# A change to a kernel

A Trainium2 kernel in Tile. Each change is traced through the code before it is run; then its result is given, and at the end why.

## The inputs

From the reference program:

~~~python
D_MODEL = 1024
BATCH = 1
SEQ = 256
DEPTH = 1
N_MIXERS = 3
N_MEM = 256
MIX_WIDTH = (3 * D_MODEL) // 4
XATTN_HEADS = 4
XATTN_WIDTH = D_MODEL - MIX_WIDTH
XATTN_HEAD_DIM = XATTN_WIDTH // XATTN_HEADS
CAT_WIDTH = MIX_WIDTH + XATTN_WIDTH
S5_GROUP = 16
S5_GROUPS = MIX_WIDTH // S5_GROUP
S5_STATE = 64
S5_DT_MIN = 1e-3
S5_DT_MAX = 1e-1
S5_IN = MIX_WIDTH
ML_HEADS = 4
ML_QK = MIX_WIDTH // 2
ML_DQK = ML_QK // ML_HEADS
ML_DV = MIX_WIDTH // ML_HEADS
ML_CONV = 4
ML_CHUNK = 64
ML_IN = 2 * ML_QK + 2 * MIX_WIDTH + 2 * ML_HEADS
RET_HEADS = 4
RET_QK = MIX_WIDTH // 2
RET_DQK = RET_QK // RET_HEADS
RET_DV = MIX_WIDTH // RET_HEADS
RET_CHUNK = 128
RET_IN = 2 * RET_QK + 2 * MIX_WIDTH
ROPE_BASE = 10000.0
N_EXPERTS = 32
TOP_K = 4
D_EXPERT = D_MODEL
SWIGLU_LIMIT = 7.0
SWIGLU_ALPHA = 1.702
MOE_BLOCK = 256
DEEPNORM_ALPHA = (2.0 * DEPTH) ** 0.25
DEEPNORM_BETA = (8.0 * DEPTH) ** -0.25
LN_EPS = 1e-5
kernel_name = 'hybrid_s5_mlstm_retention_moe_deepnorm'
~~~

The reference program's inputs, by name, type and shape:

~~~text
x: float32 [1, 256, 1024]
mem: float32 [1, 256, 1024]
positions: int32 [1, 256]
mem_w_k: float32 [1024, 256]
mem_w_v: float32 [1024, 256]
l0_w_in: float32 [1024, 1024]
l0_s5_a_re: float32 [48, 64]
l0_s5_a_im: float32 [48, 64]
l0_s5_log_dt: float32 [48]
l0_s5_b_re: float32 [48, 64, 16]
l0_s5_b_im: float32 [48, 64, 16]
l0_s5_c_re: float32 [48, 16, 64]
l0_s5_c_im: float32 [48, 16, 64]
l0_s5_d: float32 [768]
l0_s5_w_glu: float32 [768, 768]
l0_s5_b_glu: float32 [768]
l1_w_in: float32 [1024, 2568]
l1_ml_conv_q: float32 [4, 384]
l1_ml_conv_k: float32 [4, 384]
l1_ml_b_i: float32 [4]
l1_ml_b_f: float32 [4]
l1_ml_norm_g: float32 [768]
l2_w_in: float32 [1024, 2560]
l2_ret_norm_g: float32 [768]
l3_w_in: float32 [1024, 1024]
l3_s5_a_re: float32 [48, 64]
l3_s5_a_im: float32 [48, 64]
l3_s5_log_dt: float32 [48]
l3_s5_b_re: float32 [48, 64, 16]
l3_s5_b_im: float32 [48, 64, 16]
l3_s5_c_re: float32 [48, 16, 64]
l3_s5_c_im: float32 [48, 16, 64]
l3_s5_d: float32 [768]
l3_s5_w_glu: float32 [768, 768]
l3_s5_b_glu: float32 [768]
w_out: float32 [1, 1024, 1024]
ln1_g: float32 [1, 1024]
ln1_b: float32 [1, 1024]
ln2_g: float32 [1, 1024]
ln2_b: float32 [1, 1024]
router_w: float32 [1, 1024, 32]
router_b: float32 [1, 32]
exp_w_gu: float32 [1, 32, 1024, 2048]
exp_b_gu: float32 [1, 32, 2048]
exp_w_down: float32 [1, 32, 1024, 1024]
exp_b_down: float32 [1, 32, 1024]
~~~

## The kernel

This version passes the check below. Parts that the changes do not touch are left out, as marked.

~~~python
import math
from contextlib import ExitStack
import concourse.bass as bass
import concourse.tile as tile
from concourse import mybir
from concourse.masks import make_identity
from concourse._compat import with_exitstack
F32 = mybir.dt.float32
I32 = mybir.dt.int32
U32 = mybir.dt.uint32
AF = mybir.ActivationFunctionType
ALU = mybir.AluOpType
AX = mybir.AxisListType
P = 128
D = 1024
NT = 256
KT = D // P
MIX = 768
NG, NS, NH = 48, 64, 16
Q, NC = 8, 32
NE = 32
CAP = 64
ALPHA = 2.0 ** 0.25
LN_EPS = 1e-5
MISS = 8192.0
NBIG = 22
# ... lines 27 to 32 left out
RND = 12582912.0
# ... lines 34 to 64 left out
    dbg=lambda name, ap: None,
):
    nc = tc.nc
    V, S, PE, G, SP = nc.vector, nc.scalar, nc.tensor, nc.gpsimd, nc.sync
    keep = ctx.enter_context(tc.tile_pool(name="keep", bufs=1))
    big = ctx.enter_context(tc.tile_pool(name="big", bufs=NBIG))
    psum = ctx.enter_context(tc.tile_pool(name="psum", bufs=8, space=bass.MemoryType.PSUM))
    dram = ctx.enter_context(tc.tile_pool(name="dram", bufs=1, space=bass.MemoryType.DRAM))
    pre = ExitStack()
    prep = pre.enter_context(tc.tile_pool(name="pre", bufs=1))
    def big_tile(name):
        return big.tile([P, 2048], F32, tag="big", name=name)
    def bank(name):
        return psum.tile([P, 512], F32, tag="ps", name=name)
    def small(name, shape=(P, NG), dt=F32):
        return prep.tile(list(shape), dt, tag=name, name=name)
    def keep_t(name, shape, dt=F32):
        return keep.tile(list(shape), dt, tag=name, name=name)
    last_of = {}
    def pin(ins):
        key = (ins.ins.engine, id(nc.cur_bb.bb))
        if key in last_of:
            tc.add_manual_dep(
                ins.ins, last_of[key],
                mybir.DependencyInfo(mybir.DependencyClass.NoSync, mybir.DependencyReason.DATA), reason="order",
            )
        last_of[key] = ins.ins.name
        return ins
    class Ordered:
        def __init__(self, eng):
            self.eng = eng
        def __getattr__(self, name):
            f = getattr(self.eng, name)
            return f if name == "dma_start" else lambda *a, **k: pin(f(*a, **k))
    S = Ordered(S)
    V = Ordered(V)
    def mm(o, lhsT, rhs, start, stop, shared=False):
        pin(PE.matmul(o, lhsT, rhs, start=start, stop=stop, skip_group_check=shared))
    def tr(o, in_, idn=None):
        pin(PE.transpose(o, in_, ident if idn is None else idn))
    def tt(o, x0, x1, op, eng=None):
        return (eng or V).tensor_tensor(out=o, in0=x0, in1=x1, op=op)
    def ts(o, x0, s1, op0, s2=None, op1=ALU.bypass, eng=None):
        return (eng or V).tensor_scalar(out=o, in0=x0, scalar1=s1, scalar2=s2, op0=op0, op1=op1)
    def stt(o, x0, s, x1, op0, op1):
        return V.scalar_tensor_tensor(out=o, in0=x0, scalar=s, in1=x1, op0=op0, op1=op1)
    ones = keep_t("ones", (P, P))
    V.memset(ones, 1.0)
    ident = keep_t("ident", (P, P))
    make_identity(nc, ident)
    def busy(n):
        ps = bank("busy") if n else None
        for _ in range(n):
            mm(ps[:, 0:P], ones, ones, True, True)
# ... lines 119 to 128 left out
    x_sb = big_tile("x_sb").rearrange("p (i d) -> p i d", i=2)
# ... lines 130 to 164 left out
    for hf, eng in ((0, V.tensor_copy), (1, S.copy)):
# ... lines 166 to 184 left out
    dbg("@xT", None)
    def transposed(name, src):
        t = big_tile(name).rearrange("p (k n) -> p k n", k=KT)
        for i in range(2):
            for k4 in range(2):
                ps = bank(f"{name}{i}{k4}")
                for k in range(4):
                    kt = 4 * k4 + k
                    tr(ps[:, P * k : P * k + P], src[:, i, kt * P : (kt + 1) * P])
                S.copy(t[:, 4 * k4 : 4 * k4 + 4, i * P : (i + 1) * P], ps.rearrange("p (k n) -> p k n", k=4))
        return t
# ... lines 196 to 214 left out
    def together(*chains):
        chains = list(chains)
        while chains:
            chains = [c for c in chains if next(c, chains) is not chains]
    dt, mag, tmp = small("dt"), small("mag"), small("tmp")
    den, num, co_re, co_im = small("den"), small("num"), small("co_re"), small("co_im")
    def denominator():
        yield tt(den, lam_re, lam_re, ALU.mult)
        yield tt(tmp, lam_im, lam_im, ALU.mult)
        yield tt(den, den, tmp, ALU.add)
        yield V.reciprocal(den, den)
    together(dve_exp(dt, par[:, 2, :], "ea"), denominator())
    ang, kf, r1, r2, sgn = small("ang"), small("kf"), small("r1"), small("r2"), small("sgn")
    sn, cs, kh, dl = small("sn"), small("cs"), small("kh"), small("dl")
    def series(o, coef, last):
        yield ts(o, r2, coef[-1], ALU.mult)
        for ck in coef[-2:0:-1]:
            yield stt(o, o, ck, r2, ALU.add, ALU.mult)
        yield stt(o, o, coef[0], last, ALU.add, ALU.mult)
# ... lines 234 to 244 left out
        for _ in range(6):
# ... lines 246 to 252 left out
    def sign():
        for _ in range(3):
            yield
        yield ts(kh, kf, 0.5, ALU.mult, RND, ALU.add)
        yield ts(kh, kh, RND, ALU.subtract, -2.0, ALU.mult)
        yield tt(kh, kh, kf, ALU.add)
        yield tt(kh, kh, kh, ALU.mult)
        yield ts(sgn, kh, -2.0, ALU.mult, 1.0, ALU.add)
    def magnitude():
        yield tt(dl, dt, lam_re, ALU.mult)
        yield from dve_exp(mag, dl, "eb")
    together(angle(), sign(), magnitude())
    def cmul(o_re, o_im, x_re, x_im, y_re, y_im, t1, t2):
        tt(t1, x_re, y_re, ALU.mult)
        tt(t2, x_im, y_im, ALU.mult)
        tt(o_re, t1, t2, ALU.subtract)
        tt(t1, x_re, y_im, ALU.mult)
        tt(t2, x_im, y_re, ALU.mult)
        tt(o_im, t1, t2, ALU.add)
# ... lines 272 to 286 left out
    for n in (1, 2, 4):
        top = [apw[:, k, n : n + 1, :].to_broadcast([P, n, NG]) for k in range(2)]
        cmul(
            apw[:, 0, n + 1 : 2 * n + 1, :], apw[:, 1, n + 1 : 2 * n + 1, :],
            apw[:, 0, 1 : n + 1, :], apw[:, 1, 1 : n + 1, :], top[0], top[1], t1[:, 0:n, :], t2[:, 0:n, :],
        )
    tab = [bank("tab0")[:, 0 : (Q + 1) * NG], bank("tab1")[:, 0 : (Q + 1) * NG]]
    S.copy(tab[0], apw[:, 0].rearrange("p k g -> p (k g)"))
    S.mul(tab[1], apw[:, 1].rearrange("p k g -> p (k g)"), sga)
    tab = [t.rearrange("p (k g) -> p g k", g=NG) for t in tab]
    ca, cb = mats(
        "cab", lambda h: rawc[:, h].rearrange("g q p -> g (q p)"),
        lambda o, v: S.mul(o, v, sgc), lambda o, v, pq: S.mul(o, v, sgc[pq]),
    )
    ca_pad = pad[1]
    G.memset(ca_pad[:, 768:784], 0.0)
    bbt = big_tile("bbt")
    bba, bbb = (bbt[:, 768 * k : 768 * k + 768].rearrange("p (g h) -> p g h", h=NH) for k in range(2))
    tt(bba, ba, co_re.unsqueeze(2).to_broadcast([P, NG, NH]), ALU.mult)
    tt(ba, bb_, co_im.unsqueeze(2).to_broadcast([P, NG, NH]), ALU.mult)
    tt(bba, bba, ba, ALU.add)
    for q in range(2):
        S.copy(bbb[64 * q : 64 * q + 64], bba[64 - 64 * q : P - 64 * q])
    dbg("apw", apw)
    dbg("@M1A", None)
    ptmp = [big_tile(f"ptmp{k}") for k in range(2)]
    def power(name, j, k0, m):
        gs = slice(16 * j, 16 * j + 16)
        o = big_tile(name)
        for dst, mat, tb in ((o, m[0], tab[0]), (ptmp[j % 2], m[1], tab[1])):
            tt(
                dst.rearrange("p (g k h) -> p g k h", g=16, k=Q),
                mat[:, gs, :].unsqueeze(2).to_broadcast([P, 16, Q, NH]),
                tb[:, gs, k0 : k0 + Q].unsqueeze(3).to_broadcast([P, 16, Q, NH]), ALU.mult,
            )
        tt(o, o, ptmp[j % 2], ALU.add, G)
        return [o[:, P * g : P * g + P] for g in range(16)]
    m1p = sum((power(f"m1p{j}", j, 0, (bba, bbb)) for j in range(3)), [])
    dbg("@LD", None)
# ... lines 326 to 331 left out
    for kt in range(KT):
        for q in range(6):
            mm(
                ups[q // 2][:, NT * (q % 2) : NT * (q % 2) + NT], win[kt][:, P * q : P * q + P], xT[:, kt, :],
                kt == 0 and q % 2 == 0, kt == KT - 1, True,
            )
    ut = big_tile("ut")[:, 0:1536].rearrange("p (q s c) -> p q s c", q=6, s=Q)
    for b in range(3):
        S.copy(
            ut[:, 2 * b : 2 * b + 2].rearrange("p q s c -> p q c s"),
            ups[b].rearrange("p (q c s) -> p q c s", q=2, s=Q),
        )
    ud = dram.tile([MIX, NT], F32, tag="ud", name="ud")
# ... lines 345 to 354 left out
    def proj(name, o, lhs_of, rhs_of):
        ps = bank(name)
        for q in range(2):
            for kt in range(KT):
                mm(ps[:, NT * q : NT * q + NT], lhs_of(q, kt), rhs_of(q, kt), kt == 0, kt == KT - 1)
        S.copy(o, ps.rearrange("p (q n) -> p q n", q=2))
    proj("qps", xqT, lambda q, kt: win[kt][:, MIX + P * q : MIX + P * q + P], lambda q, kt: xT[:, kt, :])
    dbg("@M1B", None)
    m1t = []
    for j in range(3):
        t = big_tile(f"m1t{j}")
        for g4 in range(4):
            ps = bank(f"m1tp{j}{g4}")
            for n in range(4):
                tr(ps[:, P * n : P * n + P], m1p[16 * j + 4 * g4 + n])
            S.copy(t[:, 512 * g4 : 512 * g4 + 512], ps)
        m1t += [t[:, P * g : P * g + P] for g in range(16)]
    dbg("@W", None)
# ... lines 373 to 376 left out
    for a in range(2):
        pa = slice(64 * a, 64 * a + 64)
        for o, src in ((cv[pa, 0], cs), (cv[pa, 1], sn), (mv_[pa], mag)):
            G.tensor_copy(o, src[pa].rearrange("p (r a) -> p a r", a=2)[:, a])
    e_, f_ = small("e_", (P, 2, 24)), small("f_", (P, 2, 24))
    r8 = small("r8", (P, 24, NC))
# ... lines 383 to 388 left out
    def cmul4(o_re, o_im, x_re, x_im, y_re, y_im, t):
        yield tt(t[0], x_re, y_re, ALU.mult)
        yield tt(t[1], x_im, y_im, ALU.mult)
        yield tt(t[2], x_re, y_im, ALU.mult)
        yield tt(t[3], x_im, y_re, ALU.mult)
        yield tt(o_re, t[0], t[1], ALU.subtract)
        yield tt(o_im, t[2], t[3], ALU.add)
    def sq(o, i_):
        return cmul4(o[:, 0], o[:, 1], i_[:, 0], i_[:, 1], i_[:, 0], i_[:, 1], s4)
    for o, i_ in ((e_, cv), (f_, e_), (e_, f_)):
        together(sq(o, i_))
# ... lines 400 to 402 left out
    while n < NC:
        b_ = [cur[:, q].unsqueeze(2).to_broadcast([P, 24, n]) for q in range(2)]
        together(
            cmul4(
                wre[:, :, n : 2 * n], wim[:, :, n : 2 * n], wre[:, :, 0:n], wim[:, :, 0:n], b_[0], b_[1],
                [u[:, :, 0:n] for u in us],
            ),
            sq(nxt, cur) if 2 * n < NC else iter(()),
        )
        n, cur, nxt = 2 * n, nxt, cur
    for _ in range(3):
        tt(mv_, mv_, mv_, ALU.mult)
    G.tensor_copy(r8, mv_.unsqueeze(2).to_broadcast([P, 24, NC]))
    G.memset(r8[:, :, 0], 0.0)
    dbg("@K", None)
# ... lines 418 to 421 left out
    for b in range(3):
        ps = bank(f"kb{b}")
        for l in range(4):
            for j in range(4):
                g = 12 * j + 4 * b + l
                mm(
                    ps[32 * j : 32 * j + 32, P * l : P * l + P], ca_pad[:, NH * g : NH * g + 2 * NH], m1p[g],
                    l == 0, True, True,
                )
        S.copy(kr[:, b, :], ps)
    for b in range(3):
        ps = bank(f"kc{b}")
        for l in range(4):
            tr(ps[:, P * l : P * l + P], kr[:, b, P * l : P * l + P])
        S.copy(
            k_sb.rearrange("p (j l) h -> p l j h", j=4)[:, 4 * b : 4 * b + 4],
            ps.rearrange("p (l j h) -> p l j h", l=4, j=4)[:, :, :, 0:NH],
# ... lines 439 to 441 left out
    kd = dram.tile([48, row], F32, tag="kd", name="kd")
    SP.dma_start(kd[:, 0 : 7 * 256].rearrange("r (k n) -> r k n", k=7), zt.unsqueeze(1).to_broadcast([48, 7, 256]))
    tj = []
    for j in range(3):
# ... lines 446 to 453 left out
        SP.dma_start(t, bass.AP(tensor=kj.tensor, offset=kj.offset, ap=[[256, Q], [row, NH], [1, 2048]]))
# ... lines 455 to 458 left out
    dbg("@KM", None)
    proj("kps", kT, lambda q, kt: wk[:, kt, P * q : P * q + P], lambda q, kt: memT[:, kt, :])
    wr = keep_t("wr", (P, KT, NE))
    SP.dma_start(wr, router_w[0].rearrange("(k p) n -> p k n", p=P))
    bgu = keep_t("bgu", (2 * NE, D))
    for b in range(2):
        SP.dma_start(bgu[NE * b : NE * b + NE, :], b_gu[0, :, D * b : D * b + D])
    dbg("@SM", None)
    scores = []
    for i in range(2):
        sc = [bank(f"sc{i}{e}") for e in range(2)]
        for h2 in range(2):
            for e in range(2):
                pe = slice(64 * e, 64 * e + 64)
                mm(
                    sc[e][:, NT * h2 : NT * h2 + NT], xqT[pe, h2, i * P : (i + 1) * P], kT[pe, h2, :],
                    True, True, True,
                )
        scores.append(sc)
    dbg("@SIN", None)
    s_in = big_tile("s_in")[:, 0:1536].rearrange("p (l n) -> p l n", l=6)
    for r2 in range(3):
        ps = bank(f"sip{r2}")
        for rr in range(2):
            for a in range(2):
                for j in range(4):
                    gl = 2 * (2 * r2 + rr) + a
                    mm(
                        ps[32 * j : 32 * j + 32, 256 * rr : 256 * rr + 256]
                        .rearrange("p (q a s) -> p a q s", q=2, a=2)[:, a],
                        u_sb[:, 12 * j + gl, :], m1t[12 * j + gl].rearrange("p (q s) -> p q s", q=2),
                        rr == 0 and a == 0, True, True,
                    )
        S.copy(s_in[:, 2 * r2 : 2 * r2 + 2, :], ps.rearrange("p (l n) -> p l n", l=2))
    svt = big_tile("sv")
    sv = [svt[:, 768 * q : 768 * q + 768] for q in range(2)]
    for q in range(2):
        dst = sv[q].rearrange("p (j l c) -> p l j c", j=4, l=6)
        for l0, l1 in ((0, 4), (4, 6)):
            ps = bank(f"stp{q}{l0}")
            for n in range(l1 - l0):
                tr(ps[:, P * n : P * n + P], s_in[:, l0 + n, P * q : P * q + P])
            S.copy(dst[:, l0:l1], ps[:, 0 : P * (l1 - l0)].rearrange("p (l j c) -> p l j c", j=4, c=NC))
    dbg("@M2A", None)
    m2 = sum((power(f"m2{j}", j, 1, (ca, cb)) for j in range(3)), [])
    dbg("@SMb", None)
    prob = big_tile("prob").rearrange("p (i h m) -> p i h m", i=2, h=4)
    for i, sc in enumerate(scores):
        mx, sm = small(f"mx{i}", (P, 4)), small(f"sm{i}", (P, 4))
        for e in range(2):
# ... lines 509 to 513 left out
        for hd in range(4):
            S.activation(
                prob[:, i, hd, :], sc[hd % 2][:, NT * (hd // 2) : NT * (hd // 2) + NT], AF.Exp,
                bias=mx[:, hd : hd + 1], scale=0.125, accum_out=sm[:, hd : hd + 1],
            )
        V.reciprocal(sm, sm)
# ... lines 520 to 527 left out
    r8f = r8.rearrange("p r c -> p (r c)")
    for o, x0, x1, op in ((g_re, s_re, s_im, ALU.add), (g_im, s_im, s_re, ALU.subtract)):
        tt(ta, x0, w_re, ALU.mult)
        tt(tb, x1, w_im, ALU.mult)
        tt(ta, ta, tb, op)
        V.tensor_tensor_scan(out=o, data0=r8f, data1=ta, initial=0.0, op0=ALU.mult, op1=ALU.add)
# ... lines 534 to 536 left out
    def load_wo(k2):
        t = big_tile(f"wo{k2}").rearrange("p (k n) -> p k n", k=2)
        if k2 == 3:
            SP.dma_start(t, w_out[0, MIX:D, :].rearrange("(k p) n -> p k n", p=P))
        elif k2 < 2:
            SP.dma_start(t, ov[0:P, 2 * k2 : 2 * k2 + 2, :])
        else:
            op = ov[P:192].rearrange("r (q e) n -> e r q n", e=2)
            for e in range(2):
                SP.dma_start(t[64 * e : 64 * e + 64], op[e])
        return [t[:, 0, :], t[:, 1, :]]
    wo += load_wo(3)
    dbg("@SC2", None)
# ... lines 550 to 552 left out
    def most(t):
        return t.rearrange("p (r c) -> p r c", c=NC)[:, :, 0 : NC - 1]
    for q, y0, y1, op in ((0, w_re, w_im, ALU.subtract), (1, w_im, w_re, ALU.add)):
        tt(most(ta), most(g_re), most(y0), ALU.mult)
        tt(most(tb), most(g_im), most(y1), ALU.mult)
        for a in range(2):
            pa = slice(64 * a, 64 * a + 64)
            tt(xv[64 * q : 64 * q + 64, a, :, 1:NC], most(ta)[pa], most(tb)[pa], op)
    dbg("@VM", None)
    proj("vmp", vm, lambda q, kt: memT[:, kt, P * q : P * q + P], lambda q, kt: wv[:, kt, :])
    dbg("@LGL", None)
    wgl = []
    gv = w_glu.rearrange("(j r) n -> r j n", r=192)
    for k2 in range(3):
        t = big_tile(f"wgl{k2}")[:, 0:1536].rearrange("p (k n) -> p k n", k=2)
        if k2 < 2:
            SP.dma_start(t, gv[0:P, 2 * k2 : 2 * k2 + 2, :])
        else:
            gp = gv[P:192].rearrange("r (q e) n -> e r q n", e=2)
            for e in range(2):
# ... lines 573 to 577 left out
    for i in range(2):
        for m in range(2):
            ps = bank(f"pTp{i}{m}")
            for hd in range(4):
                tr(ps[:, P * hd : P * hd + P], prob[:, i, hd, m * P : (m + 1) * P])
            S.copy(pT[:, m, :, i * P : (i + 1) * P], ps.rearrange("p (h n) -> p h n", h=4))
    pv = bank("pv")
    for h2 in range(2):
        for m in range(2):
            for e in range(2):
                hd = 2 * h2 + e
                mm(
                    pv[64 * e : 64 * e + 64, NT * h2 : NT * h2 + NT], vm[:, m, 64 * hd : 64 * hd + 64],
                    pT[:, m, hd, :], m == 0 and h2 == 0, m == 1, True,
                )
    S.copy(ymem, pv.rearrange("p (q n) -> p q n", q=2))
    for k2 in range(3):
        wo += load_wo(k2)
# ... lines 596 to 598 left out
    def out_mem(i):
        for hf in range(2):
            for q in range(2):
                mm(yp[i][hf], cat[q][:, i * P : (i + 1) * P], wo[q][:, 512 * hf : 512 * hf + 512], q == 0, False)
    out_mem(1)
    dbg("@Yt", None)
    yb = [bank(f"yb{b}") for b in range(3)]
    def y_out(gl, j):
        return yb[gl // 4][32 * j : 32 * j + 32, P * (gl % 4) : P * (gl % 4) + P]
    for gl in range(12):
        for j in range(4):
            mm(
                y_out(gl, j).rearrange("p (t h) -> p t h", h=NH), u_sb[:, 12 * j + gl, :], tj[12 * j + gl],
                gl % 4 == 0, False, True,
            )
    dbg("@Yx", None)
    for gl in range(12):
        for j in range(4):
            mm(
                y_out(gl, j), xs[:, 12 * j + gl, :], m2[12 * j + gl],
                False, True, True,
            )
    dbg("@GEL", None)
# ... lines 622 to 633 left out
    for t4 in range(2):
        ts_ = slice(4 * t4, 4 * t4 + 4)
        ps = bank(f"yTa{t4}")
        for t in range(4):
            tr(ps[:, P * t : P * t + P], yg[:, 4 * t4 + t, 0:8, :].rearrange("p g h -> p (g h)"))
        (S.copy if t4 else V.tensor_copy)(yT_v[:, ts_, 0:4, :], ps.rearrange("p (t q c) -> p t q c", t=4, q=4))
    for t4 in range(2):
        ts_ = slice(4 * t4, 4 * t4 + 4)
        ps = bank(f"yTb{t4}")
        for t in range(4):
            tr(ps[0:64, P * t : P * t + P], yg[:, 4 * t4 + t, 8:12, :].rearrange("p g h -> p (g h)"))
        for e, eng in ((0, V.tensor_copy), (1, S.copy)):
            eng(
                yT_v[64 * e : 64 * e + 64, ts_, 4:6, :],
                ps[0:64, :].rearrange("p (t q e c) -> p e t q c", t=4, q=2, e=2)[:, e],
            )
    bgp = bank("bgp")
    tr(bgp[:, 0:6], bg6, ident[0:6, 0:6])
    bglu = small("bglu", (P, 6))
    V.tensor_copy(bglu, bgp[:, 0:6])
    tr(bgp[:, 8:24], gl16, ident[0:16, 0:16])
    gcol, wg, rb2 = small("gcol", (P, 16)), keep_t("wg", (P, KT, NE)), keep_t("rb2", (1, NE))
    V.tensor_copy(gcol, bgp[:, 8:24])
    tt(wg, wr, gcol[:, 0:KT].unsqueeze(2).to_broadcast([P, KT, NE]), ALU.mult, G)
    rbp = bank("rbp")
    for kt in range(KT):
        mm(rbp[0:1, 0:NE], gcol[:, KT + kt : KT + kt + 1], wr[:, kt, :], kt == 0, False)
    mm(rbp[0:1, 0:NE], ones[0:1, 0:1], rb, False, True)
    V.tensor_copy(rb2, rbp[0:1, 0:NE])
    ymT = big_tile("ymT")[:, 0:1536].rearrange("p (q n) -> p q n", q=6)
    for mq in range(6):
        ps = bank(f"zp{mq}")
        for kq in range(6):
            if mq < 4:
                mm(ps[:, 0:NT], wgl[kq][:, 192 * mq : 192 * mq + P], yT[:, kq, :], kq == 0, kq == 5)
                continue
            for e in range(2):
                c0 = 192 * (2 * (mq - 4) + e) + P
                mm(ps[64 * e : 64 * e + 64, 0:NT], wgl[kq][:, c0 : c0 + 64], yT[:, kq, :], kq == 0, kq == 5, True)
        S.activation(sgm[:, mq % 2, :], ps[:, 0:NT], AF.Sigmoid, bias=bglu[:, mq : mq + 1], scale=1.0)
        tt(ymT[:, mq, :], yT[:, mq, :], sgm[:, mq % 2, :], ALU.mult)
    dbg("ymT", ymT)
    dbg("@OUT", None)
    x_sb = big_tile("x2").rearrange("p (i d) -> p i d", i=2)
    for i in (1, 0):
        SP.dma_start(x_sb[:, i, :], x[0, i * P : (i + 1) * P, :])
    gb = big_tile("gb").rearrange("p (r n) -> p r n", r=2)
    def spread(o, src):
        for r in range(2):
            for hf in range(2):
                ps = bank(f"{o.name}{r}{hf}")
                mm(ps, ident[0:2, r : r + 1].to_broadcast([2, P]), src[:, 512 * hf : 512 * hf + 512], True, True)
                S.copy(o[:, r, 512 * hf : 512 * hf + 512], ps)
    for r, src in enumerate((ln1_g, ln1_b)):
        SP.dma_start(gb[:, r, :], src.rearrange("o n -> (o n)").partition_broadcast(P))
    def norm_stats(pre_, hf, n):
        st = keep_t(f"st{n}", (P, 2, 6)) if hf == 0 else norm_of[n]
        norm_of[n] = st
        V.bn_stats(st[:, hf, :], pre_[:, 512 * hf : 512 * hf + 512])
    norm_of = {}
    def norm_of_stats(n):
        mv = keep_t(f"mv{n}", (P, 2))
        ve, yv, tv_ = (keep_t(f"{k}{n}", (P, 1)) for k in ("ve", "yv", "tv"))
        sh = keep_t(f"sh{n}", (P, 1), I32)
        V.bn_aggr(mv, norm_of[n])
        ts(ve, mv[:, 1:2], LN_EPS, ALU.add)
        ts(sh, ve.bitcast(I32), 1, ALU.arith_shift_right)
        ts(yv.bitcast(I32), sh, -1.0, ALU.mult, float(0x5F3759DF), ALU.add)
        f = 1.0
        for _ in range(3):
            stt(tv_, yv, ve, yv, ALU.mult, ALU.mult)
            stt(yv, tv_, 3.0 * f * f, yv, ALU.subtract, ALU.mult)
            f = -2.0 * f**3
        ts(yv, yv, 1.0 / f, ALU.mult)
        return mv[:, 0:1], yv
    iota_i, iota_j = small("iota_i", (P, CAP), I32), small("iota_j", (P, NE), I32)
    iota64 = keep_t("iota64", (P, CAP))
    G.iota(iota_i, pattern=[[1, CAP]], base=-int(MISS), channel_multiplier=0)
    G.tensor_copy(iota64, iota_i)
    iota32 = keep_t("iota32", (P, NE))
    G.iota(iota_j, pattern=[[1, NE]], base=0, channel_multiplier=0)
    G.tensor_copy(iota32, iota_j)
    lower = keep_t("lower", (P, P))
    G.affine_select(
        out=lower, in_=ones, compare_op=ALU.is_gt, fill=0.0, base=0, pattern=[[1, P]], channel_multiplier=-1
    )
    h_sb = big_tile("h_sb").rearrange("p (i d) -> p i d", i=2)
    def affine(i, hf, eng):
        hs = slice(512 * hf, 512 * hf + 512)
        tt(h_sb[:, i, hs], x_sb[:, i, hs], gb[:, 0, hs], ALU.mult, eng)
        tt(h_sb[:, i, hs], h_sb[:, i, hs], gb[:, 1, hs], ALU.add, eng)
    cat += [ymT[:, q, :] for q in range(6)]
    for i in range(2):
        for hf in range(2):
            hs = slice(512 * hf, 512 * hf + 512)
            for q in range(2, 8):
                mm(yp[i][hf], cat[q][:, i * P : (i + 1) * P], wo[q][:, hs], False, q == 7)
            stt(x_sb[:, i, hs], x_sb[:, i, hs], ALPHA, yp[i][hf], ALU.mult, ALU.add)
            norm_stats(x_sb[:, i, :], hf, f"a{i}")
        mean, rs = norm_of_stats(f"a{i}")
        for hf in range(2):
            hs = slice(512 * hf, 512 * hf + 512)
            ts(x_sb[:, i, hs], x_sb[:, i, hs], mean, ALU.subtract, rs, ALU.mult)
        affine(i, 0, G)
        if i == 0:
            affine(i, 1, G)
    bdt = big_tile("bd")
    bd = bdt[0:NE, 0:D]
    SP.dma_start(bd, b_down[0])
    dbg("@router", None)
    hT = big_tile("hT").rearrange("p (k n) -> p k n", k=KT)
    lg, m8, ix = keep_t("lg", (P, 2, NE)), keep_t("m8", (P, 2, 8)), keep_t("ix", (P, 2, 8), U32)
    ixf, ex, sm2 = keep_t("ixf", (P, 2, 4)), keep_t("ex", (P, 2, 4)), keep_t("sm2", (P, 2))
    oh4, og4 = (bdt[:, D + NT * k : D + NT * k + NT].rearrange("p (i k e) -> p i k e", i=2, e=NE) for k in (1, 2))
    msk, gate, rk = (keep_t(n, (P, 2, NE)) for n in ("msk", "gate", "rk"))
    def logits(i):
        for k4 in range(2):
            ps = bank(f"hTp{i}{k4}")
            for k in range(4):
                kt = 4 * k4 + k
                tr(ps[:, P * k : P * k + P], x_sb[:, i, kt * P : (kt + 1) * P])
            S.copy(hT[:, 4 * k4 : 4 * k4 + 4, i * P : (i + 1) * P], ps.rearrange("p (k n) -> p k n", k=4))
        ps = bank(f"lgp{i}")
        mm(ps[0:NE, 0:P], rb2, ones[0:1, :], True, False)
        for kt in range(KT):
            mm(ps[0:NE, 0:P], wg[:, kt, :], hT[:, kt, i * P : (i + 1) * P], False, kt == KT - 1)
        lgt = bdt[0:NE, D + 768 + P * i : D + 768 + P * i + P]
        S.copy(lgt, ps[0:NE, 0:P])
        return lgt
    def logits_t(i, lgt):
        ps = bank(f"lgq{i}")
        tr(ps[:, 0:NE], lgt, ident[0:NE, 0:NE])
        return ps[:, 0:NE]
    def chosen(i, lgp):
        V.tensor_copy(lg[:, i, :], lgp)
        V.max(out=m8[:, i, :], in_=lg[:, i, :])
        V.max_index(out=ix[:, i, :], in_max=m8[:, i, :], in_values=lg[:, i, :])
        V.tensor_copy(ixf[:, i, :], ix[:, i, 0:4])
        tt(
            oh4[:, i], iota32.unsqueeze(1).to_broadcast([P, 4, NE]), ixf[:, i].unsqueeze(2).to_broadcast([P, 4, NE]),
            ALU.is_equal,
        )
        V.tensor_reduce(out=msk[:, i, :], in_=oh4[:, i].rearrange("p k e -> p e k"), axis=AX.X, op=ALU.add)
    def ranks(i, ps):
        stt(rk[:, i, :], msk[:, i, :], -MISS, ps, ALU.mult, ALU.add)
    def up_bias(n, sel):
        ps = [bank(f"gu{b}_{n}") for b in range(2)]
        for hf in range(2):
            for b in range(2):
                mm(
                    ps[b][64 * hf : 64 * hf + 64, :], sel[b],
                    bgu[NE * b : NE * b + NE, 512 * hf : 512 * hf + 512], True, False, True,
                )
        return ps
    def sel_of(e):
        return [ident[NE * b : NE * b + NE, NE * b + e : NE * b + e + 1].to_broadcast([NE, CAP]) for b in range(2)]
    lg0 = logits(0)
    ps = up_bias("e0", sel_of(0))
# ... lines 792 to 795 left out
    rkp0, rkp1 = bank("rkp0"), bank("rkp1")
    mm(rkp0[:, 0:NE], lower, msk[:, 0, :], True, True)
    ranks(0, rkp0[:, 0:NE])
    busy(2)
    lg1 = logits_t(1, lg1)
    mm(rkp1[:, 0:NE], ones, msk[:, 0, :], True, False, True)
    dbg("@experts", None)
    acc = big_tile("acc").rearrange("p (i d) -> p i d", i=2)
    def acc_init():
        ps = bank("gTp")
        for i in range(2):
            tr(ps[0:NE, P * i : P * i + P], gate[:, i, :])
        gT = bdt[0:NE, D : D + 2 * P].rearrange("p (i t) -> p i t", i=2)
        S.copy(gT, ps[0:NE, 0:NT].rearrange("p (i n) -> p i n", i=2))
        for i in range(2):
            for hf in range(2):
                ps = bank(f"aip{i}{hf}")
                mm(ps, gT[:, i, :], bd[:, 512 * hf : 512 * hf + 512], True, True)
                V.scalar_tensor_tensor(
                    out=acc[:, i, 512 * hf : 512 * hf + 512], in0=h_sb[:, i, 512 * hf : 512 * hf + 512],
                    scalar=ALPHA, in1=ps, op0=ALU.mult, op1=ALU.add,
                )
    pre.close()
    work = ctx.enter_context(tc.tile_pool(name="work", bufs=2))
    def wt(shape, tag, name, dt=F32):
        n = 2 if tag in ("ogT", "y") else 1
        return work.tile(list(shape), dt, tag=tag, name=f"{tag}_{name}", bufs=n)
    def gather(n, rank, base, between=lambda: None):
        oh = wt((P, 2, CAP), "oh", n)
        ps = bank(f"xgp_{n}")
        for i in range(2):
            if i:
                between()
            ts(oh[:, i, :], base, rank[i], ALU.is_equal)
            for kt in range(KT):
                mm(
                    ps[:, CAP * kt : CAP * kt + CAP], h_sb[:, i, kt * P : (kt + 1) * P], oh[:, i, :],
                    kt == 0 and i == 0, i == 1, True,
                )
        xg = wt((P, KT, CAP), "xg", n)
        S.copy(xg, ps.rearrange("p (k c) -> p k c", k=KT))
        return xg
    def slot_gates(og, rank, gt, base):
        for i in range(2):
            ts(og[:, i, :], base, rank[i], ALU.is_equal, gt[i], ALU.mult)
    def gates_t(n, og, k):
        ps = bank(f"ogp_{n}")
        for i in range(2):
            tr(ps[0:k, P * i : P * i + P], og[:, i, 0:k])
        ogT = wt((P, 2, P), "ogT", n)
        S.copy(ogT[0:k], ps[0:k, 0:NT].rearrange("p (i t) -> p i t", i=2))
        return ogT
    def up(ps, xg, w_of):
        for kt in range(KT):
            w = w_of(kt)
            for b in range(2):
                for hf in range(2):
                    mm(
                        ps[b][64 * hf : 64 * hf + 64, :], xg[:, kt, :],
                        w[:, D * b + 512 * hf : D * b + 512 * hf + 512], False, kt == KT - 1, True,
                    )
    def act(n, ps):
        xl_, xr = wt((P, 512), "xl", n), wt((P, 512), "xr", n)
        sg = wt((P, 512), "sg", n)
        V.tensor_scalar(out=xl_, in0=ps[0], scalar1=7.0, scalar2=None, op0=ALU.min)
        S.activation(sg, xl_, AF.Sigmoid, scale=1.702)
        V.tensor_scalar(out=xr, in0=ps[1], scalar1=7.0, scalar2=-7.0, op0=ALU.min, op1=ALU.max)
        V.scalar_tensor_tensor(out=xr, in0=xr, scalar=1.0, in1=xl_, op0=ALU.add, op1=ALU.mult)
        V.tensor_tensor(out=xr, in0=xr, in1=sg, op=ALU.mult)
        return xr
    def act_t(n, a):
        ps = bank(f"atp_{n}")
        for c in range(4):
            tr(ps[:, P * c : P * c + P], a[:, P * c : P * c + P])
        at = wt((P, 512), "xl", f"t{n}")
        S.copy(at, ps)
        at = at.rearrange("p (c s) -> p c s", c=4)
        return at
    def down(n, at, w_of, y):
        ps = bank(f"dn_{n}")
        for kk in range(KT):
            w = w_of(kk)
            for dh in range(2):
                mm(
                    ps[64 * dh : 64 * dh + 64, :], at[:, kk % 4, 64 * (kk // 4) : 64 * (kk // 4) + 64],
                    w[:, 512 * dh : 512 * dh + 512], kk == 0, kk == KT - 1, True,
                )
        for dh, eng in ((0, V.tensor_copy), (1, S.copy)):
            eng(y[:, 512 * dh : 512 * dh + 512], ps[64 * dh : 64 * dh + 64, :])
    def combine(n, y, ogT, done=lambda i, dh: None):
        for i in range(2):
            for dh in range(2):
                ps = bank(f"cb{i}{dh}_{n}")
                ds_ = slice(512 * dh, 512 * dh + 512)
                mm(ps, ogT[:, i, :], y[:, ds_], True, True)
                last_of["acc"] = tt(acc[:, i, ds_], acc[:, i, ds_], ps, ALU.add).ins.name
                done(i, dh)
    def load_gu(n, src, kt):
        t = big_tile(f"gu{kt}_{n}")
        SP.dma_start(t, src[kt * P : (kt + 1) * P, :])
        return t
    def load_down(n, src, k2):
        t = big_tile(f"dn{k2}_{n}").rearrange("p (k n) -> p k n", k=2)
        SP.dma_start(t, src[2 * k2 * P : (2 * k2 + 2) * P, :].rearrange("(k p) n -> p k n", p=P))
        return [t[:, 0, :], t[:, 1, :]]
    def gather_of(e, *between):
        return gather(f"e{e}", [rk[:, i, e : e + 1] for i in range(2)], iota64, *between)
    def slot_gates_of(e):
        slot_gates(
            og[:, :, CAP * (e % 2) : CAP * (e % 2) + CAP], [rk[:, i, e : e + 1] for i in range(2)],
            [gate[:, i, e : e + 1] for i in range(2)], iota64,
        )
    def rest_of_ranks():
        chosen(1, lg1)
        busy(3)
        mm(rkp1[:, 0:NE], lower, msk[:, 1, :], False, True, True)
        ranks(1, rkp1[:, 0:NE])
        busy(2)
    xg = gather_of(0, rest_of_ranks)
    V = nc.vector
    for i in range(2):
        tt(ex[:, i, :], m8[:, i, 0:4], m8[:, i, 0:1].to_broadcast([P, 4]), ALU.subtract)
        S.activation(ex[:, i, :], ex[:, i, :], AF.Exp, accum_out=sm2[:, i : i + 1])
    V.reciprocal(sm2, sm2)
    tt(ex, ex, sm2.unsqueeze(2).to_broadcast([P, 2, 4]), ALU.mult)
    tt(og4, oh4, ex.unsqueeze(3).to_broadcast([P, 2, 4, NE]), ALU.mult)
    for i in range(2):
        V.tensor_reduce(out=gate[:, i, :], in_=og4[:, i].rearrange("p k e -> p e k"), axis=AX.X, op=ALU.add)
    og = wt((P, 2, 2 * CAP), "og", "e0")
    slot_gates_of(0)
    cnt_f = keep_t("cnt_f", (1, 1))
    dbg("rk", rk)
    dbg("gate", gate)
    y = last = None
    for e in range(NE):
        gu = [load_gu(f"e{e}", w_gu[0, e], kt) for kt in range(KT)]
        dn = []
        for k2 in range(4):
            dn += load_down(f"e{e}", w_down[0, e], k2)
        if e == NE - 1:
            cnt = wt((1, 1), "cnt", "cnt", I32)
            tc.add_manual_dep(
                V.tensor_copy(cnt, cnt_f).ins, last_of["acc"],
                mybir.DependencyInfo(mybir.DependencyClass.NoSync, mybir.DependencyReason.DATA), reason="order",
            )
            fullest = nc.values_load(cnt, min_val=0, max_val=NT)
        up(ps, xg, lambda kt: gu[kt])
        if e == 0:
            for i in range(2):
                mm(rkp0[0:1, NE : 2 * NE], ones[:, 0:1], msk[:, i, :], i == 0, i == 1, True)
            V.tensor_reduce(out=cnt_f, in_=rkp0[0:1, NE : 2 * NE], axis=AX.X, op=ALU.max)
            acc_init()
        a = act(f"e{e}", ps)
        if e % 2 == 0:
            y = wt((P, D), "y", f"e{e}")
        if last is not None:
            combine(*last)
            last = None
        if e + 1 < NE:
            if e % 2:
                ogT = gates_t(f"e{e}", og, P)
                og = wt((P, 2, 2 * CAP), "og", f"e{e + 1}")
            xg = gather_of(e + 1)
            slot_gates_of(e + 1)
        elif e % 2:
            ogT = gates_t(f"e{e}", og, P)
        at = act_t(f"e{e}", a)
        if e + 1 < NE:
            ps = up_bias(f"e{e + 1}", sel_of(e + 1))
        down(f"e{e}", at, lambda kk: dn[kk], y[64 * (e % 2) : 64 * (e % 2) + 64, :])
        if e % 2:
            last = (f"e{e}", y, ogT)
    combine(*last)
    with tc.If(fullest > CAP):
        ecur, pidx = keep_t("ecur", (P, 1)), keep_t("pidx", (P, 1))
        pidx_i, tidx = keep_t("pidx_i", (P, 1), I32), keep_t("tidx", (P, 1), I32)
        G.iota(pidx_i, pattern=[[0, 1]], base=0, channel_multiplier=1)
        V.tensor_scalar(out=tidx, in0=pidx_i, scalar1=31, scalar2=None, op0=ALU.bitwise_and)
        V.tensor_copy(pidx, tidx)
        V.memset(ecur, 0.0)
        with tc.For_i(0, NE, 1) as e:
            eoh, esel = wt((P, NE), "eoh", "f"), wt((P, 1), "esel", "f")
            V.tensor_scalar(out=eoh, in0=iota32, scalar1=ecur, scalar2=None, op0=ALU.is_equal)
            V.tensor_tensor(out=esel, in0=pidx, in1=ecur, op=ALU.is_equal)
            er, eg, et = wt((P, 2), "er", "f"), wt((P, 2), "eg", "f"), wt((P, 2, NE), "et", "f")
            eb = eoh.unsqueeze(1).to_broadcast([P, 2, NE])
            V.tensor_tensor(out=et, in0=rk, in1=eb, op=ALU.mult)
            V.tensor_reduce(out=er, in_=et, axis=AX.X, op=ALU.add)
            V.tensor_tensor(out=et, in0=gate, in1=eb, op=ALU.mult)
            V.tensor_reduce(out=eg, in_=et, axis=AX.X, op=ALU.add)
            sel = [esel[NE * b : NE * b + NE, :].to_broadcast([NE, CAP]) for b in range(2)]
            for rnd in range(1, NT // CAP):
                base = wt((P, CAP), "base", f"b{rnd}")
                ts(base, iota64, float(CAP * rnd), ALU.add)
                og = wt((P, 2, 2 * CAP), "og", f"f{rnd}")
                erank = [er[:, i : i + 1] for i in range(2)]
                xg = gather(f"f{rnd}", erank, base)
                slot_gates(og[:, :, 0:CAP], erank, [eg[:, i : i + 1] for i in range(2)], base)
                ogT = gates_t(f"f{rnd}", og, CAP)
                gsrc = w_gu[0, bass.ds(e, 1)].rearrange("o k n -> (o k) n")
                dsrc = w_down[0, bass.ds(e, 1)].rearrange("o k n -> (o k) n")
                ps = up_bias(f"f{rnd}", sel)
                up(ps, xg, lambda kt: load_gu(f"f{rnd}", gsrc, kt))
                a = act(f"f{rnd}", ps)
                dn = []
                for k2 in range(4):
                    dn += load_down(f"f{rnd}", dsrc, k2)
                y = wt((P, D), "y", f"f{rnd}")
                down(f"f{rnd}", act_t(f"f{rnd}", a), lambda kk: dn[kk], y[0:CAP, :])
                combine(f"f{rnd}", y[0:CAP, :], ogT[0:CAP])
            V.tensor_scalar(out=ecur, in0=ecur, scalar1=1.0, scalar2=None, op0=ALU.add)
    dbg("@ln2", None)
    rows2 = big_tile("rows2")[0:2, 0:D]
    for r, src in enumerate((ln2_g, ln2_b)):
        SP.dma_start(rows2[r : r + 1, :], src)
    gb2 = big_tile("gb2").rearrange("p (r n) -> p r n", r=2)
    spread(gb2, rows2)
    for i in range(2):
        o = big_tile(f"o{i}")[:, 0:D]
        for hf in range(2):
            norm_stats(acc[:, i, :], hf, f"b{i}")
        mean, rs = norm_of_stats(f"b{i}")
        for hf in range(2):
            hs = slice(512 * hf, 512 * hf + 512)
            stt(acc[:, i, hs], acc[:, i, hs], mean, gb2[:, 0, hs], ALU.subtract, ALU.mult)
            stt(o[:, hs], acc[:, i, hs], rs, gb2[:, 1, hs], ALU.mult, ALU.add)
            (SP if hf else S).dma_start(out[0, i * P : (i + 1) * P, hs], o[:, hs])
_INS = [
    'x', 'mem', 'mem_w_k', 'mem_w_v', 'l0_w_in', 'l0_s5_a_re', 'l0_s5_a_im', 'l0_s5_log_dt', 'l0_s5_b_re',
    'l0_s5_b_im', 'l0_s5_c_re', 'l0_s5_c_im', 'l0_s5_d', 'l0_s5_w_glu', 'l0_s5_b_glu', 'w_out', 'ln1_g', 'ln1_b',
    'ln2_g', 'ln2_b', 'router_w', 'router_b', 'exp_w_gu', 'exp_b_gu', 'exp_w_down', 'exp_b_down',
]
_OUTS = [((1, 256, 1024), 'float32')]
def kernel(**inputs):
    import numpy as _np
    import concourse.bacc as _bacc
    import concourse.tile as _tile
    from concourse import mybir as _mybir
    from concourse.bass_utils import run_bass_kernel_spmd as _run
    nc = _bacc.Bacc("TRN2", target_bir_lowering=False, num_devices=1)
    arrays, args = {}, []
    for name in _INS:
        a = _np.ascontiguousarray(inputs[name])
        arrays[f"in_{name}_dram"] = a
        args.append(nc.dram_tensor(f"in_{name}_dram", a.shape, _mybir.dt.from_np(a.dtype), kind="ExternalInput").ap())
    for i, (shape, dtype) in enumerate(_OUTS):
        dt = _mybir.dt.from_np(_np.dtype(dtype))
        args.append(nc.dram_tensor(f"out_{i}_dram", shape, dt, kind="ExternalOutput").ap())
    with _tile.TileContext(nc) as tc:
        kernel_body(tc, *args)
    r = _run(nc, [arrays], core_ids=[0])
    got = tuple(r.results[0][f"out_{i}_dram"] for i in range(len(_OUTS)))
    return got[0]
~~~

## The check

Each version is built for the chip and then run in the instruction-level simulator with its race detector on. The run must end, and the outputs must be finite and agree with the reference within bounds. A version can fail by a data race, a semaphore race, a deadlock, NaN or inf, wrong values, a read of memory that it has not written, or a refusal by the build. The simulator fills memory that was never written with NaN and refuses most reads of bytes that still belong to an earlier tile. Tile gives a tile its slot at its first write; tiles of one tag take their slots in the order in which the code first writes them, while other ready work may be reordered; a deadlock over slots is found when the kernel is built.

## Change 1, to the kernel above

~~~diff
--- before.py
+++ after.py
@@ -678,18 +678,12 @@
     for i in (1, 0):
         SP.dma_start(x_sb[:, i, :], x[0, i * P : (i + 1) * P, :])
     gb = big_tile("gb").rearrange("p (r n) -> p r n", r=2)
-    def spread(o, src):
-        for r in range(2):
-            for hf in range(2):
-                ps = bank(f"{o.name}{r}{hf}")
-                mm(ps, ident[0:2, r : r + 1].to_broadcast([2, P]), src[:, 512 * hf : 512 * hf + 512], True, True)
-                S.copy(o[:, r, 512 * hf : 512 * hf + 512], ps)
     for r, src in enumerate((ln1_g, ln1_b)):
         SP.dma_start(gb[:, r, :], src.rearrange("o n -> (o n)").partition_broadcast(P))
-    def norm_stats(pre_, hf, n):
+    def norm_stats(half, hf, n):
         st = keep_t(f"st{n}", (P, 2, 6)) if hf == 0 else norm_of[n]
         norm_of[n] = st
-        V.bn_stats(st[:, hf, :], pre_[:, 512 * hf : 512 * hf + 512])
+        V.bn_stats(st[:, hf, :], half)
     norm_of = {}
     def norm_of_stats(n):
         mv = keep_t(f"mv{n}", (P, 2))
@@ -729,8 +723,8 @@
             for q in range(2, 8):
                 mm(yp[i][hf], cat[q][:, i * P : (i + 1) * P], wo[q][:, hs], False, q == 7)
             stt(x_sb[:, i, hs], x_sb[:, i, hs], ALPHA, yp[i][hf], ALU.mult, ALU.add)
-            norm_stats(x_sb[:, i, :], hf, f"a{i}")
-        mean, rs = norm_of_stats(f"a{i}")
+            norm_stats(x_sb[:, i, hs], hf, f"{i}")
+        mean, rs = norm_of_stats(f"{i}")
         for hf in range(2):
             hs = slice(512 * hf, 512 * hf + 512)
             ts(x_sb[:, i, hs], x_sb[:, i, hs], mean, ALU.subtract, rs, ALU.mult)
@@ -907,10 +901,9 @@
         )
     def rest_of_ranks():
         chosen(1, lg1)
-        busy(3)
         mm(rkp1[:, 0:NE], lower, msk[:, 1, :], False, True, True)
         ranks(1, rkp1[:, 0:NE])
-        busy(2)
+        busy(3)
     xg = gather_of(0, rest_of_ranks)
     V = nc.vector
     for i in range(2):
@@ -926,8 +919,35 @@
     cnt_f = keep_t("cnt_f", (1, 1))
     dbg("rk", rk)
     dbg("gate", gate)
+    def finish(n, src, early):
+        o = big_tile(f"o_{n}").rearrange("p (i d) -> p i d", i=2)
+        for i in range(2):
+            for hf in range(2):
+                early(i, hf)
+                norm_stats(src[i][hf], hf, f"{i}")
+            mean, rs = norm_of_stats(f"{i}")
+            nb = keep_t(f"nb{i}", (P, 1))
+            stt(nb, mean, -1.0, rs, ALU.mult, ALU.mult)
+            for hf in (1, 0):
+                hs = slice(512 * hf, 512 * hf + 512)
+                oh = o[:, i, hs]
+                if hf:
+                    S.activation(oh, src[i][hf], AF.Identity, bias=nb, scale=rs)
+                    tt(oh, oh, gb2[:, 0, hs], ALU.mult, G)
+                    tt(oh, oh, gb2[:, 1, hs], ALU.add, V if i else G)
+                else:
+                    stt(oh, src[i][hf], mean, gb2[:, 0, hs], ALU.subtract, ALU.mult)
+                    stt(oh, oh, rs, gb2[:, 1, hs], ALU.mult, ALU.add)
+            for hf in range(2):
+                hs = slice(512 * hf, 512 * hf + 512)
+                (SP if hf else S).dma_start(out[0, i * P : (i + 1) * P, hs], o[:, i, hs])
     y = last = None
     for e in range(NE):
+        if e == NE - 2:
+            rows2 = big_tile("rows2")[0:2, 0:D]
+            for r, src in enumerate((ln2_g, ln2_b)):
+                SP.dma_start(rows2[r : r + 1, :], src)
+            gb2 = big_tile("gb2").rearrange("p (r n) -> p r n", r=2)
         gu = [load_gu(f"e{e}", w_gu[0, e], kt) for kt in range(KT)]
         dn = []
         for k2 in range(4):
@@ -945,6 +965,18 @@
                 mm(rkp0[0:1, NE : 2 * NE], ones[:, 0:1], msk[:, i, :], i == 0, i == 1, True)
             V.tensor_reduce(out=cnt_f, in_=rkp0[0:1, NE : 2 * NE], axis=AX.X, op=ALU.max)
             acc_init()
+        if e == NE - 2:
+            for r in range(2):
+                for hf in range(2):
+                    hs = slice(512 * hf, 512 * hf + 512)
+                    bc = bank(f"bc{r}{hf}")
+                    mm(bc, ident[0:2, r : r + 1].to_broadcast([2, P]), rows2[:, hs], True, True)
+                    S.copy(gb2[:, r, hs], bc)
+        if e == NE - 1:
+            accp = [[bank(f"accp{i}{hf}") for hf in range(2)] for i in range(2)]
+            for i in range(2):
+                for hf in range(2):
+                    mm(accp[i][hf], ident, acc[:, i, 512 * hf : 512 * hf + 512], True, False)
         a = act(f"e{e}", ps)
         if e % 2 == 0:
             y = wt((P, D), "y", f"e{e}")
@@ -965,7 +997,14 @@
         down(f"e{e}", at, lambda kk: dn[kk], y[64 * (e % 2) : 64 * (e % 2) + 64, :])
         if e % 2:
             last = (f"e{e}", y, ogT)
-    combine(*last)
+    _, y, ogT = last
+    finish(
+        "e", accp,
+        lambda i, hf: mm(accp[i][hf], ogT[:, i, :], y[:, 512 * hf : 512 * hf + 512], False, True),
+    )
+    for i in range(2):
+        for hf in range(2):
+            S.copy(acc[:, i, 512 * hf : 512 * hf + 512], accp[i][hf])
     with tc.If(fullest > CAP):
         ecur, pidx = keep_t("ecur", (P, 1)), keep_t("pidx", (P, 1))
         pidx_i, tidx = keep_t("pidx_i", (P, 1), I32), keep_t("tidx", (P, 1), I32)
@@ -1004,22 +1043,9 @@
                 down(f"f{rnd}", act_t(f"f{rnd}", a), lambda kk: dn[kk], y[0:CAP, :])
                 combine(f"f{rnd}", y[0:CAP, :], ogT[0:CAP])
             V.tensor_scalar(out=ecur, in0=ecur, scalar1=1.0, scalar2=None, op0=ALU.add)
-    dbg("@ln2", None)
-    rows2 = big_tile("rows2")[0:2, 0:D]
-    for r, src in enumerate((ln2_g, ln2_b)):
-        SP.dma_start(rows2[r : r + 1, :], src)
-    gb2 = big_tile("gb2").rearrange("p (r n) -> p r n", r=2)
-    spread(gb2, rows2)
-    for i in range(2):
-        o = big_tile(f"o{i}")[:, 0:D]
-        for hf in range(2):
-            norm_stats(acc[:, i, :], hf, f"b{i}")
-        mean, rs = norm_of_stats(f"b{i}")
-        for hf in range(2):
-            hs = slice(512 * hf, 512 * hf + 512)
-            stt(acc[:, i, hs], acc[:, i, hs], mean, gb2[:, 0, hs], ALU.subtract, ALU.mult)
-            stt(o[:, hs], acc[:, i, hs], rs, gb2[:, 1, hs], ALU.mult, ALU.add)
-            (SP if hf else S).dma_start(out[0, i * P : (i + 1) * P, hs], o[:, hs])
+        finish(
+            "f", [[acc[:, i, 512 * hf : 512 * hf + 512] for hf in range(2)] for i in range(2)], lambda i, hf: None
+        )
 _INS = [
     'x', 'mem', 'mem_w_k', 'mem_w_v', 'l0_w_in', 'l0_s5_a_re', 'l0_s5_a_im', 'l0_s5_log_dt', 'l0_s5_b_re',
     'l0_s5_b_im', 'l0_s5_c_re', 'l0_s5_c_im', 'l0_s5_d', 'l0_s5_w_glu', 'l0_s5_b_glu', 'w_out', 'ln1_g', 'ln1_b',
~~~

### Trace

1. The diff, in order.
 - `spread` is deleted. `norm_stats` takes a half instead of a row, and its LN1 tags become `st0`, `st1`, `mv0` and so on, in `keep` (bufs=1).
 - `rest_of_ranks` loses one `busy(2)`, and its `busy(3)` moves to the end: tag "ps".
 - New `finish`: tile `o_{n}` (tag "big"), `nb0/nb1` in `keep`, work on VectorE, ScalarE and GpSimd, DMAs to `out`.
 - At `e == 30`: `rows2`, `gb2` (tag "big") and four `bc` banks. At `e == 31`: four `accp` banks opened with `ident` times `acc`.
 - The last `combine` is replaced by `finish("e", accp, ...)`, then four copies `accp` to `acc`.
 - The tail after the If is removed; `finish("f", ...)` stands inside the If.

2. Names. Does anything printed still call `spread`? Its only printed call was `spread(gb2, rows2)`, which goes too. `gb2` and `accp` are locals of the body, assigned at e=30 and e=31 before `finish` is called. `V` is `nc.vector` by then, so `V if i else G` gives a plain engine. The new loop names `hs`, `r`, `src` in the body do not reach into functions, since `affine` and `finish` bind their own `hs`. Names hold.

3. Shared `keep` tags. `st0`, `mv0`, `ve0`, `yv0`, `tv0`, `sh0` are now allocated for LN1, for `finish("e")` and for `finish("f")`, one slot each. Could the second allocation wait for ever? The last LN1 reader of `mv0`/`yv0` is `ts(x_sb..., mean, ALU.subtract, rs, ALU.mult)`, long before expert 31. The readers in `finish("e")` are the activation and the two `stt`, all issued before the If. Each earlier tile therefore has only earlier accessors. The pool also shrinks: the a/b pairs collapse and only `nb0/nb1` come in.

4. `rest_of_ranks`. `rkp1` was opened by `mm(rkp1, ones, msk0, True, False, True)` and closed by the `lower` matmul with start False. Both remain, in that order on TensorE. `busy` writes a separate bank with `ones`, which nobody reads. Removing filler removes no wait that data needs, because `ranks(1, ...)` still reads `rkp1` through the tracked dependency.

5. PSUM slots, 8 banks. At e=30 `gu0`, `gu1` are live, possibly `dn_e29`, then four `bc`: 7. Each `bc` is freed by `S.copy(gb2[:, r, hs], bc)`, which waits on its matmul. At e=31 the earlier banks that can be live are `gu0_e31`, `gu1_e31`, `dn_e30`; four `accp` make 7. Next come `ogp_e31` (8), `atp_e31`, `dn_e31`. Can they get banks? `dn_e30` is freed by the copies into `y`, the two `gu` banks by `act`, `ogp` by its ScalarE copy. None of these waits on the closing of `accp`, so no cycle forms.

6. Is `acc` complete when `accp` is opened? At e=29 `last` is set; e=30 runs `combine(*last)` and sets `last = None`. At e=31 the block `mm(accp[i][hf], ident, acc...)` therefore reads all pairs through 28/29, ordered behind the VectorE adds by tracked reads. At e=31 `if last is not None` does not fire. After the loop `last = ("e31", y, ogT)`, whose `y` holds e30 in rows 0–63 and e31 in rows 64–127; `ogT` is made by the `elif e % 2` branch. Nothing is counted twice or dropped.

7. Accumulation bits. The `ident` matmul has start True over 512 fp32 columns, 128 rows: exactly one bank. The closing matmul `mm(accp[i][hf], ogT[:, i, :], y..., False, True)` covers the same extent. The Trainium skill's PSUM page says a start clears only its own bank and quadrants; matmuls between go to other tiles, hence other banks. The second matmul adds.

8. Big slots, 22. At e=30: `h_sb`, `acc`, `rows2`, 12 weight tiles make 15. `gb2` is first written by `S.copy` after e30's loads and before e31's, making 16; six remain for e31's prefetch. If e29 weights still fill the rest, they are freed by e29's own matmuls, which precede. At the end: `o_e` with the three long ones. In the fallback, 12 + `h_sb`, `acc`, `gb2`, `o_f` fit. Does `gb2` lack a writer? r and hf cover all four 512 blocks of both rows. `rows2` rows 0 and 1 are filled by two DMAs before the matmuls that contract exactly 2 partitions.

9. Operands in `finish`. `bn_stats` reads 512 fp32 from one bank. `stt(oh, src, mean, gb2...)` has one PSUM tensor input; the Trainium skill's PSUM page gives two as the fault, and pointer scalars do not count. GpSimd gets only `oh` and `gb2`, both SBUF. ScalarE takes `accp` with `[P,1]` bias and scale, which the skill's ScalarE page allows.

10. Values. `nb` is -mean·rs, so Identity gives (src-mean)·rs, then times `gb2[0]`, plus `gb2[1]`. The hf=0 branch gives (src-mean)·g·rs + b. Same formula. Both halves' stats are taken before `norm_of_stats`, and both halves of `oh` are written before the DMAs.

11. Bank clashes. VectorE reads `accp[i][0]` while ScalarE reads `accp[i][1]`: different banks. `bn_stats` and the activation on the same bank are same-tensor accesses of two engines, which Tile orders. `S.copy(acc, accp)` comes after the activations on ScalarE, and its write of `acc` follows TensorE's read as a tracked WAR.

12. The fallback. Are two writes of `out` ordered? `finish("f")` DMAs the same rows as `finish("e")`. This matters only if `fullest > 64`; mean load is 256·4/32 = 32, so the branch is improbable. The `acc` needed there is restored by the four copies before it. Whether Tile orders the two DRAM writes of a plain kernel argument the printed lines do not settle.

13. Weighing. No certain fault was found. The riskiest new access is holding four `accp` banks open across expert 31, closed by the count of 7 live banks and by the start-True `ident` matmul owning a whole bank. The remaining doubt is the double write of `out` in the unlikely branch. The expected outcome is a pass.

Verdict before the run: it passes the check (chance of passing: 83 in 100).

### Result

The version deadlocked.

~~~text
DeadlockException: Deadlock detected!
Tile gu0_f1_5733 (needed by I-5672, BassTileLoopBlock from kernel.py::1015) is waiting for a slot of tag 'big' of pool 'big' (bufs=22); only 3 of that tag's slots are held (by acc_1386, gb2_5333, h_sb_1225), but this control-flow block can't start until as many are free as its body uses.
If the tiles on a line above must be live at the same time, raise bufs= for their tag or give some of them another tag.
  line 1070, in kernel: with _tile.TileContext(nc) as tc:
~~~

## Trying a fix

The message says the loop block cannot get its `big` slots: of 22, `acc`, `gb2` and `h_sb` hold 3, so 19 are free and the body uses more. Each round takes eight `gu` and four `dn` tiles, 36 over three rounds, so the body can prefetch beyond step 8's twelve. Before the change only `acc` and `h_sb` were live there, leaving 20, which sufficed. The line that sets it off is `finish("f", ...)` after the loop: it reads the `gb2` written at expert 30 and keeps that tile live across a loop that never touches it. The repair chosen is to free this slot during the loop. Loading the two rows again after the loop does so. A separate 8 KiB buffer would cost scarce SBUF, and a smaller `NBIG` would squeeze the earlier phases.

~~~diff
--- before.py
+++ after.py
@@ -1044,4 +1044,7 @@
                 combine(f"f{rnd}", y[0:CAP, :], ogT[0:CAP])
             V.tensor_scalar(out=ecur, in0=ecur, scalar1=1.0, scalar2=None, op0=ALU.add)
+        gb2 = big_tile("gb2f").rearrange("p (r n) -> p r n", r=2)
+        for r, src in enumerate((ln2_g, ln2_b)):
+            SP.dma_start(gb2[:, r, :], src.rearrange("o n -> (o n)").partition_broadcast(P))
         finish(
             "f", [[acc[:, i, 512 * hf : 512 * hf + 512] for hf in range(2)] for i in range(2)], lambda i, hf: None
~~~

The last reader of the first `gb2` is now in `finish("e")`, so only `acc` and `h_sb` are held at the loop and 20 slots are free, as before the change. `finish` reads the rebound name when called. The new tile and `o_f` are first written after the loop tiles, so they should not take loop slots. Remaining risks are the accounting of the enclosing If and the second write of `out`; both weigh less than the restored count. Chance of passing: 85 in 100.

The patched version passed the check.

The run confirms that one holder fewer lets the loop block be placed, and that the enclosing If can be placed too. It does not show that the fallback ran, and the patched version was not run on a chip. The patch cures the fault for the check; the fallback gives up reuse of the loaded `gb2` and fetches both rows again. The costs of "A separate 8 KiB buffer" and of a smaller `NBIG` rest partly on left-out lines and were not tried.

## Why change 1 failed

The deciding rule is the one the message gives: a control-flow block can't start until enough slots of a tag are free for its body. A tile written before the block and read after it, by work that has to wait for the block, holds its slot throughout, even where the block never names it.

Before the change the tail wrote `rows2` and `gb2` only after the If, which protected the loop's share of the tag. The patched version writes the copy which the fallback reads after the loop, though still inside the If. The number of free slots that the block asks for is not printed; the runs only place it above 19 and at most 20.

On a chip. The build stops while the instructions are being ordered, so no program exists and nothing reaches a chip.

The trace in hindsight. Step 8 went wrong: "In the fallback, 12 + `h_sb`, `acc`, `gb2`, `o_f` fit." It took one round's tiles as the demand, although `for rnd in range(1, NT // CAP)` unrolls three rounds into one loop body, and it left out that the block waits for its whole demand at once.

The step named `gb2` among the holders without asking what that cost. Setting the starting kernel's tail beside the new one shows one slot fewer across the same body, in a tag whose count was known good there only with two holders.

Step 13 therefore ranked the PSUM banks as riskiest and missed this. The doubt of step 12 stands in the patched version too: `finish("f")` still writes the rows that `finish("e")` wrote. Step 3's list of readers leaves out, among others, `stt(nb, mean, -1.0, rs, ALU.mult, ALU.mult)`; it too is issued before the If, so that step's conclusion stands.

To carry over. When a change makes a tile live across a Tile loop or If, recount the slots of its tag left free for the whole body, with unrolled rounds included, against what the earlier version left free.
